# A change to a kernel

A Trainium2 kernel in raw Bass. Each change is traced through the code before it is run; then its result is given, and at the end why.

## The inputs

From the reference program:

~~~python
D_MODEL = 1024
BATCH = 1
SEQ = 2048
DEPTH = 1
CHUNK = 64
MEM_LEN = 256
D_CONV = 3 * D_MODEL // 8
CONV_K = 31
D_POOL = 3 * D_MODEL // 8
POOL_WINDOWS = (2, 4, 8, 16)
N_POOL_GROUPS = len(POOL_WINDOWS)
POOL_GROUP = D_POOL // N_POOL_GROUPS
D_MEM = D_MODEL - D_CONV - D_POOL
N_MEM_HEADS = 4
MEM_HEAD_DIM = D_MEM // N_MEM_HEADS
D_MIX = D_CONV + D_POOL + D_MEM
D_IN = 2 * D_CONV + D_POOL + D_MEM
D_FF = 11 * D_MODEL // 4
FFN_K = 3
LN_EPS = 1e-5
DEEPNORM_ALPHA = (2.0 * DEPTH) ** 0.25
DEEPNORM_BETA = (8.0 * DEPTH) ** -0.25
kernel_name = "hybrid_conv_pool_memxattn_deepnorm_encoder"
_drawn_inputs = setup_inputs
def setup_inputs(seed: int = 0) -> dict:
    key = jax.random.key(seed)
    ks = jax.random.split(key, 24)
    f32 = jnp.float32
    nrm = lambda k, shape, s: jax.random.normal(k, shape, f32) * s
    L = DEPTH
    return {
        "x": nrm(ks[0], (BATCH, SEQ, D_MODEL), 1.0),
        "mem": nrm(ks[1], (BATCH, MEM_LEN, D_MODEL), 1.0),
        "ln0_g": 1.0 + nrm(ks[2], (D_MODEL,), 0.02),
        "ln0_b": nrm(ks[3], (D_MODEL,), 0.02),
        "w_in": nrm(ks[4], (L, D_MODEL, D_IN), D_MODEL ** -0.5),
        "conv_w": nrm(ks[5], (L, CONV_K, D_CONV), CONV_K ** -0.5),
        "conv_b": nrm(ks[6], (L, D_CONV), 0.02),
        "conv_ln_g": 1.0 + nrm(ks[7], (L, D_CONV), 0.02),
        "conv_ln_b": nrm(ks[8], (L, D_CONV), 0.02),
        "pool_w": nrm(ks[9], (L, N_POOL_GROUPS, POOL_GROUP, POOL_GROUP), POOL_GROUP ** -0.5),
        "pool_scale": 1.0 + nrm(ks[10], (L, D_POOL), 0.1),
        "w_mk": nrm(ks[11], (L, D_MODEL, D_MEM), D_MODEL ** -0.5),
        "w_mv": nrm(ks[12], (L, D_MODEL, D_MEM), D_MODEL ** -0.5 * DEEPNORM_BETA),
        "w_out": nrm(ks[13], (L, D_MIX, D_MODEL), D_MIX ** -0.5 * DEEPNORM_BETA),
        "ln1_g": 1.0 + nrm(ks[14], (L, D_MODEL), 0.02),
        "ln1_b": nrm(ks[15], (L, D_MODEL), 0.02),
        "w_up": nrm(ks[16], (L, D_MODEL, 2 * D_FF), D_MODEL ** -0.5),
        "ffn_conv_w": nrm(ks[17], (L, FFN_K, 2 * D_FF), FFN_K ** -0.5),
        "ffn_conv_b": nrm(ks[18], (L, 2 * D_FF), 0.02),
        "w_down": nrm(ks[19], (L, D_FF, D_MODEL), D_FF ** -0.5 * DEEPNORM_BETA),
        "ln2_g": 1.0 + nrm(ks[20], (L, D_MODEL), 0.02),
        "ln2_b": nrm(ks[21], (L, D_MODEL), 0.02),
    }
def setup_inputs(seed=0):
    import zlib
    import numpy as np
    out = dict(_drawn_inputs(seed))
    spreads = {}
    factors = {'mem': 3.846,
     'ln0_g': 2.669,
     'ln0_b': 2.992,
     'conv_b': 7.414,
     'conv_ln_g': 40.429,
     'conv_ln_b': 44.094,
     'w_mk': 4.455,
     'w_mv': 3.731,
     'ln1_g': 2.757,
     'ln1_b': 2.748,
     'ffn_conv_b': 6.926,
     'ln2_g': 8.744,
     'ln2_b': 8.128}
    for name, (base, spread) in spreads.items():
        noise = np.random.default_rng([zlib.crc32(name.encode()), seed]).standard_normal(out[name].shape)
        drawn = base * np.exp(spread * noise) if base else spread * noise
        out[name] = __import__('jax').numpy.asarray(drawn.astype(out[name].dtype))
    for name, factor in factors.items():
        out[name] = (out[name] * factor).astype(out[name].dtype)
    return out
~~~

## The kernel

This version passes the check below. Parts that the changes do not touch are left out, as marked.

~~~python
import concourse.bass as bass
from concourse import mybir
from contextlib import ExitStack
F32 = mybir.dt.float32
F32R = mybir.dt.float32r
ACT = mybir.ActivationFunctionType
ALU = mybir.AluOpType
AX = mybir.AxisListType
P = 128
D = 1024
SEQ = 2048
KT = D // P
D_CONV = D_POOL = 3 * D // 8
CONV_K = 31
POOL_WINDOWS = (2, 4, 8, 16)
POOL_GROUP = D_POOL // len(POOL_WINDOWS)
HEADS = 4
D_MEM = D - D_CONV - D_POOL
HEAD_DIM = D_MEM // HEADS
MEM = 256
D_IN = 2 * D_CONV + D_POOL + D_MEM
D_FF = 11 * D // 4
FFB = D_FF // P
CT = D_CONV // P
QT = D_MEM // P
JT = D_IN // P
ALPHA = 2.0 ** 0.25
EPS = 1e-5
SCALE = HEAD_DIM ** -0.5
def exact_parts(hi_w, lo_w, hi_x, lo_x):
    return ((hi_w, hi_x), (hi_w, lo_x), (lo_w, hi_x))
def build_identity(nc, pool, ident, sem):
    pool.memset(ident[:, :], 0.0).then_inc(sem, 1)
    pool.wait_ge(sem, 1)
    pool.affine_select(out=ident[:, :], in_=ident[:, :], compare_op=ALU.not_equal, fill=1.0, base=0,
                       pattern=[[-1, P]], channel_multiplier=1).then_inc(sem, 1)
def rstd_on_pool(pool, st, half, step):
    n = step[1]
    pool.tensor_tensor(st[:, 13:14], st[:, 13:14], half[:, 1:2], ALU.add).then_inc(step[0], 1)
# ... lines 40 to 43 left out
    return pool.tensor_scalar(st[:, 15:16], st[:, 12:13], st[:, 14:15], -1.0, ALU.mult, ALU.mult)
POOL_ROWS = []
for _g, _w in enumerate(POOL_WINDOWS):
    _c = _g * POOL_GROUP
    while _c < (_g + 1) * POOL_GROUP:
        _p = _c % P
        _n = min((_g + 1) * POOL_GROUP - _c, P - _p, {0: 128, 32: 32, 64: 64, 96: 32}[_p])
        POOL_ROWS.append((_c // P, _p, _n, _w))
        _c += _n
def input_phase(nc, a, x0_d, mix_d):
    CH = 512
    NCH = SEQ // CH
# ... lines 56 to 61 stand in the diff
        w_hi = sb("win_hi", [P, KT, D_IN], F32R)
        w_lo = sb("win_lo", [P, KT, D_IN], F32R)
        xt_hi = sb("x0t_hi", [P, KT, CH], F32R)
# ... lines 65 to 71 stand in the diff
        qb = sb("q_out", [P, QT, CH])
        g_b = sb("ln0_gb", [P, 2, D])
        cw = sb("conv_w", [P, CT, CONV_K])
        cb = sb("conv_b", [P, CT])
        ident = sb("ident0", [P, P])
        half = sb("rstd_consts0", [P, 2])
        st = sb("ln0_stats", [P, TT, 16])
        rc = sb("pool_recip", [P, CT, PH])
        rw = sb("pool_recip_full", [P, CT, PH])
        ptmp = sb("pool_head", [P, CT, PH])
        tp = ctx.enter_context(nc.psum_tensor("tp0", [P, 2, 512], F32))
        wb = ctx.enter_context(nc.psum_tensor("wb0", [P, 6, 512], F32))
        x_loaded = [sem(f"x_loaded{i}") for i in range(2)]
        raw_loaded = [sem(f"win_loaded{i}") for i in range(2)]
        consts = sem("consts0")
        gb_loaded = sem("gb0_loaded")
        ident_ok = sem("ident0_ok")
        win_hi = sem("win_hi_done")
        win_lo = sem("win_lo_done")
        ln_stats = sem("ln0_stats_done")
        ln_var = sem("ln0_var")
        half_ok = sem("half0_ok")
        pchain = sem("pool_chain0")
        x0_norm = sem("x0_norm_done")
        x0_ready = sem("x0_ready")
        x0_stored = [sem(f"x0_stored{i}") for i in range(TT)]
        tp_ready = sem("x0t_psum")
        hi_done = sem("x0t_hi_done")
        lo_done = sem("x0t_lo_done")
# ... lines 101 to 109 stand in the diff
        order = [v for t in range(CT) for v in (t, CT + t)] + list(range(2 * CT, JT))
        def load_x(sp, c, u):
            if not (isinstance(c, int) and c * TT + u < 2):
                sp.wait_ge(x0_norm, c * TT + u - 1)
            sp.dma_start(xs[:, u % 2, :], a["x"][bass.ds(c * CH + u * P, P), :]).then_inc(x_loaded[u % 2], 16)
        def store_x0(sp, c, u):
# ... lines 116 to 130 stand in the diff
            load_x(sp, 0, 1)
            sp.dma_start(g_b[:, 0, :], a["ln0_g"].rearrange("(o n) -> o n", o=1).to_broadcast((P, D))).then_inc(gb_loaded, 16)
            sp.dma_start(g_b[:, 1, :], a["ln0_b"].rearrange("(o n) -> o n", o=1).to_broadcast((P, D))).then_inc(gb_loaded, 16)
            load_x(sp, 0, 2)
            load_x(sp, 0, 3)
            sp.dma_start(cw[:, :, :], a["conv_w"]).then_inc(consts, 16)
            sp.dma_start(cb[:, :], a["conv_b"]).then_inc(consts, 16)
            for k in range(KT):
                if k >= 2:
                    sp.wait_ge(win_lo, k - 1)
# ... lines 141 to 154 stand in the diff
            build_identity(nc, pool, ident, ident_ok)
            pool.memset(half[:, 0:1], -0.5).then_inc(half_ok, 1)
            pool.memset(half[:, 1:2], EPS).then_inc(half_ok, 1)
            pool.wait_ge(half_ok, 2)
            with pool.Fori(0, NCH) as c:
                step = [pchain, 0]
                for u in range(TT):
                    pool.wait_ge(ln_var, c * TT + u + 1)
                    rstd_on_pool(pool, st[:, u, :], half, step).then_inc(ln_stats, 1)
# ... lines 164 to 182 stand in the diff
                    for k in range(KT):
                        pairs = exact_parts(w_hi[:, k, cols], w_lo[:, k, cols], xt_hi[:, k, :], xt_lo[:, k, :])
                        for i, (w, x) in enumerate(pairs):
# ... lines 186 to 193 stand in the diff
                act.wait_ge(ln_stats, c * TT + u + 1)
                if not isinstance(c, int):
# ... lines 196 to 208 stand in the diff
                        ins = act.activation(vg[:, 0, j, 0:CH], src, ACT.Copy)
                    elif j < 2 * CT:
                        ins = act.activation(vg[:, 1, j - CT, 0:CH], src, ACT.Sigmoid)
                    elif j < 3 * CT:
                        ins = act.activation(pin[:, j - 2 * CT, PH:PH + CH], src, ACT.Copy)
                    else:
# ... lines 215 to 232 stand in the diff
            def link(ins):
                made[0] += 1
                ins.then_inc(chain, 1)
                dve.wait_ge(chain, made[0])
            def reset():
                dve.sem_clear(chain)
                made[0] = 0
            def stats(c, u):
                dve.wait_ge(x_loaded[u % 2], 16 * (c * (TT // 2) + u // 2 + 1))
                dve.bn_stats(st[:, u, 0:6], xs[:, u % 2, 0:512])
                link(dve.bn_stats(st[:, u, 6:12], xs[:, u % 2, 512:1024]))
                dve.bn_aggr(st[:, u, 12:14], st[:, u, 0:12]).then_inc(ln_var, 1)
            def affine(c, u):
                dve.wait_ge(x0_norm, c * TT + u + 1)
                link(dve.tensor_tensor(x0[:, u, :], x0[:, u, :], g_b[:, 0, :], ALU.mult))
                dve.tensor_tensor(x0[:, u, :], x0[:, u, :], g_b[:, 1, :], ALU.add).then_inc(x0_ready, 1)
            def layer_norm(c):
                stats(c, 0)
                for u in range(1, TT):
# ... lines 252 to 317 stand in the diff
                link(dve.memset(rc[p:p + n, t, :], 1.0 / w))
                for i in range(w - 1):
# ... lines 320 to 339 stand in the diff
    TT = CH // P
    MT = MEM // P
    with ExitStack() as ctx:
        sb = lambda n, s, d=F32: ctx.enter_context(nc.sbuf_tensor(n, s, d))
        sem = lambda n: ctx.enter_context(nc.semaphore(n))
        wo_hi = sb("wout_hi", [P, KT, D], F32R)
        wo_lo = sb("wout_lo", [P, KT, D], F32R)
        mx_hi = sb("mix_hi", [P, 2, KT, CH], F32R)
        mx_lo = sb("mix_lo", [P, 2, KT, CH], F32R)
# ... lines 349 to 368 left out
        ident = sb("ident1", [P, P])
# ... lines 370 to 372 left out
        ps_s = ctx.enter_context(nc.psum_tensor("scores_ps", [P, 2, 512], F32))
        ps_t = ctx.enter_context(nc.psum_tensor("probT_ps", [P, 2, 512], F32))
        ps_o = ctx.enter_context(nc.psum_tensor("attn_ps", [P, 512], F32))
        ps_m = ctx.enter_context(nc.psum_tensor("moment_ps", [P, 512], F32))
        ps_y = ctx.enter_context(nc.psum_tensor("y_ps", [P, 2, 512], F32))
        consts = sem("consts1")
        ident_ok = sem("ident1_ok")
# ... lines 380 to 428 left out
        chain = sem("dve_chain1")
# ... lines 430 to 439 left out
        fold_pairs = {ci: [di for di in range(CT) if any(
            g * POOL_GROUP < (ci + 1) * P and (g + 1) * POOL_GROUP > ci * P and
            g * POOL_GROUP < (di + 1) * P and (g + 1) * POOL_GROUP > di * P for g in range(len(POOL_WINDOWS)))]
            for ci in range(CT)}
        pool_blocks = []
        for g in range(len(POOL_WINDOWS)):
# ... lines 446 to 450 left out
        def load_chunk(sp, c, s):
            sp.dma_start(mc[:, s, :, :], mix_d[:, bass.ds(c * CH, CH)].rearrange("(k p) s -> p k s", p=P)).then_inc(mc_loaded[s], 16)
        def store_x1(sp, c, u):
            sp.wait_ge(x1_ready, c * TT + u + 1)
            sp.dma_start(x1_d[bass.ds(c * CH + u * P, P), :], r1[:, u, :]).then_inc(x1_stored[u], 16)
        def load_x0(sp, c, u):
            if not (isinstance(c, int) and c == 0):
                sp.wait_ge(y_used, 2 * ((c - 1) * TT + u) + 2)
            sp.dma_start(xr[:, u, :], x0_d[bass.ds(c * CH + u * P, P), :]).then_inc(x_loaded[u], 16)
        @block.sync
        def _(sp):
# ... lines 462 to 464 left out
            sp.dma_start(g_b[:, 0, :], a["ln1_g"].rearrange("(o n) -> o n", o=1).to_broadcast((P, D))).then_inc(consts, 16)
            sp.dma_start(g_b[:, 1, :], a["ln1_b"].rearrange("(o n) -> o n", o=1).to_broadcast((P, D))).then_inc(consts, 16)
            sp.dma_start(cln[:, 0, :], a["conv_ln_g"]).then_inc(consts, 16)
            sp.dma_start(cln[:, 1, :], a["conv_ln_b"]).then_inc(consts, 16)
            sp.dma_start(psc[:, :], a["pool_scale"]).then_inc(consts, 16)
# ... lines 470 to 482 left out
            def turn_over(c, s, first=False, last=False):
                if not first:
                    if not (isinstance(c, int) and c == 1):
# ... lines 486 to 495 left out
            with sp.Fori(1, NCH // 2 - 1) as h:
                turn_over(h * 2, 0)
                turn_over(h * 2 + 1, 1)
            turn_over(NCH - 2, 0, last=True)
            turn_over(NCH - 1, 1, last=True)
            store_x1(sp, NCH - 2, 1)
            store_x1(sp, NCH - 1, 0)
            store_x1(sp, NCH - 1, 1)
            for s in x1_stored:
                sp.wait_ge(s, 16 * NCH)
        @block.gpsimd
        def _(pool):
            build_identity(nc, pool, ident, ident_ok)
            pool.memset(ones[:, :], 1.0 / D_CONV).then_inc(ident_ok, 1)
# ... lines 510 to 512 left out
            with pool.Fori(0, NCH) as c:
# ... lines 514 to 519 left out
        def _(pe):
            def scores(c, u):
# ... lines 522 to 524 left out
                cols = slice(u * P, (u + 1) * P)
                for t in range(QT):
                    kh = kt_hi[:, t, :, :].rearrange("p h m -> p (h m)")
                    kl = kt_lo[:, t, :, :].rearrange("p h m -> p (h m)")
                    for i, (w, x) in enumerate(exact_parts(q_hi[:, t, cols], q_lo[:, t, cols], kh, kl)):
# ... lines 530 to 534 left out
            def turn(c, u):
                pe.wait_ge(s_norm, c * TT + u + 1)
                for b in range(2):
                    if u > 0:
                        pe.wait_ge(t_lo, 2 * (c * TT + u) + b - 1)
                    for i in range(4):
                        n = 4 * b + i
                        last = pe.transpose(ps_t[:, b, i * P:(i + 1) * P], prob[:, u, n * P:(n + 1) * P], ident[:, :])
                    last.then_inc(t_ready, 1)
# ... lines 544 to 546 left out
            def attend(c):
                pe.wait_ge(t_lo, 2 * TT * (c + 1))
                for t in range(QT):
                    n = 0
                    for h in (2 * t, 2 * t + 1):
                        for m in range(MT):
                            b = h * MT + m
                            for w, x in exact_parts(v_hi[:, m, h, :], v_lo[:, m, h, :], pt_hi[:, b, :], pt_lo[:, b, :]):
# ... lines 555 to 557 left out
            def project(c, s, n):
                u, b = n // 2, n % 2
                if n == 0:
                    pe.wait_ge(o_lo, c + 1)
                    pe.wait_ge(c_lo, c + 1)
                    pe.wait_ge(p_l, c + 1)
                if not (isinstance(c, int) and 2 * TT * c + n < 2):
                    pe.wait_ge(y_used, 2 * TT * c + n - 1)
                tok, cols = slice(u * P, (u + 1) * P), slice(b * 512, (b + 1) * 512)
                for k in range(KT):
                    for i, (w, x) in enumerate(exact_parts(mx_hi[:, s, k, tok], mx_lo[:, s, k, tok], wo_hi[:, k, cols], wo_lo[:, k, cols])):
                        last = pe.matmul(ps_y[:, b, :], w, x, start=(k == 0 and i == 0), stop=(k == KT - 1 and i == 2))
                last.then_inc(y_ready, 1)
            pe.wait_ge(ident_ok, 3)
# ... lines 572 to 588 left out
            for ci in range(CT):
                for b in range(2):
                    n = 0
                    ds_ = fold_pairs[ci]
                    for di in ds_:
                        rows = (pw_hi[:, di, ci * P:(ci + 1) * P], pw_lo[:, di, ci * P:(ci + 1) * P])
# ... lines 595 to 601 left out
            def chunk(c, s, before):
                def unit(n):
                    if before is not None:
                        project(before, 1 - s, n)
                scores(c, 0)
                mean(c)
                unit(0)
                scores(c, 1)
                unit(1)
                variance(c)
                turn(c, 0)
                unit(2)
                turn(c, 1)
                unit(3)
                attend(c)
# ... lines 617 to 624 left out
        def _(act):
            def query_hi(c, s):
                act.wait_ge(mc_loaded[s], 16 * (c // 2 + 1) if isinstance(c, int) else 8 * (c - s) + 16)
                act.wait_ge(s_ready, c * TT)
                act.activation(q_hi[:, :, :], mc[:, s, 2 * CT:KT, :], ACT.Copy).then_inc(q_h, 1)
            def pooled_hi(c, s):
                if not (isinstance(c, int) and c < 2):
                    act.wait_ge(y_ready, (c - 1) * 2 * TT)
                act.activation(mx_hi[:, s, CT:2 * CT, :], mc[:, s, CT:2 * CT, :], ACT.Copy).then_inc(p_h, 1)
            def exps(c, u):
                act.wait_ge(s_max, c * TT + u + 1)
                act.wait_ge(t_ready, 2 * TT * c)
                for h in range(HEADS):
                    last = act.activation(prob[:, u, h * MEM:(h + 1) * MEM], ps_s[:, h // 2, (h % 2) * MEM:(h % 2 + 1) * MEM], ACT.Exp,
                                          bias=sm[:, u, HEADS + h:HEADS + h + 1], scale=SCALE, accum_out=sm[:, u, 2 * HEADS + h:2 * HEADS + h + 1])
# ... lines 640 to 643 left out
            def deviation(c):
                act.wait_ge(c_var, c + 1)
                act.wait_ge(c_scl, c)
                act.activation(crs[:, :], ps_m[:, CH:2 * CH], ACT.Sqrt, bias=eps[:, :]).then_inc(c_std, 1)
            def swish(c, s):
# ... lines 649 to 653 left out
                act.activation(mx_hi[:, s, 0:CT, :], csq[:, :, :], ACT.Copy).then_inc(c_hi, 1)
            def turned_hi(c, u):
                for b in range(2):
# ... lines 657 to 659 left out
                    act.activation(pt_hi[:, 4 * b:4 * b + 4, u * P:(u + 1) * P], ps_t[:, b, :].rearrange("p (k t) -> p k t", k=4), ACT.Copy).then_inc(t_hi, 1)
            def attn_hi(c, s):
                act.wait_ge(o_ready, c + 1)
                act.activation(mx_hi[:, s, 2 * CT:KT, :], ps_o[:, :].rearrange("p (t s) -> p t s", t=QT), ACT.Copy).then_inc(o_hi, 1)
            def norm(c, u):
                act.wait_ge(ln_stats, c * TT + u + 1)
                act.activation(r1[:, u, :], r1[:, u, :], ACT.Identity, bias=st[:, u, 15:16], scale=st[:, u, 14:15]).then_inc(ln_norm, 1)
            act.wait_ge(land[0], 16)
            act.activation(memT_hi, r_memT, ACT.Copy).then_inc(prep_hi, 1)
            act.wait_ge(land[1], 16)
            act.activation(wk_hi, r_wk, ACT.Copy).then_inc(prep_hi, 1)
            act.wait_ge(land[2], 16)
            act.activation(wv_hi, r_wv, ACT.Copy).then_inc(prep_hi, 1)
            for k in range(KT):
                act.wait_ge(wo_land[k % 2], 16 * (k // 2 + 1))
                act.activation(wo_hi[:, k, :], r1[:, k % 2, :], ACT.Copy).then_inc(wo_h, 1)
# ... lines 676 to 689 left out
            act.activation(pw_hi, r_pw, ACT.Copy).then_inc(prep_hi, 1)
            for n in range(2 * CT):
                ci, b = n // 2, n % 2
                act.wait_ge(fold_mm, 2 * CT)
                src = (ps_y[:, 0, :], ps_y[:, 1, :], ps_o[:, :], ps_m[:, :], ps_s[:, 0, :], ps_s[:, 1, :])[n]
                act.activation(wo_hi[:, CT + ci, b * 512:(b + 1) * 512], src, ACT.Copy).then_inc(fold_hi, 1)
            def chunk(c, s, before, before2, after=True):
                if before2 is not None:
                    norm(before2, 1)
                exps(c, 0)
                squares(c, s)
                if after:
                    query_hi(c + 1, 1 - s)
                exps(c, 1)
                turned_hi(c, 0)
                deviation(c)
                if before is not None:
                    norm(before, 0)
                swish(c, s)
                pooled_hi(c, s)
                turned_hi(c, 1)
                attn_hi(c, s)
# ... lines 712 to 724 left out
        def _(dve):
            made = [0]
            def link(ins):
                made[0] += 1
                ins.then_inc(chain, 1)
                dve.wait_ge(chain, made[0])
            def reset():
                dve.sem_clear(chain)
                made[0] = 0
            def query_lo(c, s):
                dve.wait_ge(q_h, c + 1)
                dve.tensor_tensor(q_lo[:, :, :], mc[:, s, 2 * CT:KT, :], q_hi[:, :, :].bitcast(F32), ALU.subtract).then_inc(q_l, 1)
                link(dve.tensor_tensor(csum[:, 0, :], mc[:, s, 0, :], mc[:, s, 1, :], ALU.add))
                dve.tensor_tensor(csum[:, 0, :], csum[:, 0, :], mc[:, s, 2, :], ALU.add).then_inc(c_sum, 1)
            def pooled_lo(c, s):
                dve.wait_ge(p_h, c + 1)
                dve.tensor_tensor(mx_lo[:, s, CT:2 * CT, :], mc[:, s, CT:2 * CT, :], mx_hi[:, s, CT:2 * CT, :].bitcast(F32), ALU.subtract).then_inc(p_l, 1)
            def maxima(c, u):
                dve.wait_ge(s_ready, c * TT + u + 1)
                link(dve.tensor_reduce(sm[:, u, 0:HEADS], ps_s[:, :, :].rearrange("p t (h m) -> p (t h) m", m=MEM), AX.X, ALU.max))
                dve.tensor_scalar(sm[:, u, HEADS:2 * HEADS], sm[:, u, 0:HEADS], -SCALE, None, ALU.mult).then_inc(s_max, 1)
# ... lines 746 to 752 left out
            def deviations(c, s):
                dve.wait_ge(c_mean, c + 1)
                mean = ps_m[:, 0:CH].rearrange("p (o s) -> p o s", o=1).to_broadcast((P, CT, CH))
                dve.tensor_tensor(mc[:, s, 0:CT, :], mc[:, s, 0:CT, :], mean, ALU.subtract).then_inc(c_dev, 1)
            def square_sum(c):
                dve.wait_ge(c_sq, c + 1)
                link(dve.tensor_tensor(csum[:, 1, :], csq[:, 0, :], csq[:, 1, :], ALU.add))
                dve.tensor_tensor(csum[:, 1, :], csum[:, 1, :], csq[:, 2, :], ALU.add).then_inc(c_sum2, 1)
            def scale_conv(c, s):
# ... lines 762 to 764 left out
                dve.tensor_tensor(mc[:, s, 0:CT, :], mc[:, s, 0:CT, :], rstd, ALU.mult).then_inc(c_scl, 1)
            def conv_lo(c, s):
                dve.wait_ge(c_hi, c + 1)
                dve.tensor_tensor(mx_lo[:, s, 0:CT, :], csq[:, :, :], mx_hi[:, s, 0:CT, :].bitcast(F32), ALU.subtract).then_inc(c_lo, 1)
            def turned_lo(c, u):
                for b in range(2):
                    dve.wait_ge(t_hi, 2 * (c * TT + u) + b + 1)
                    part = (slice(None), slice(4 * b, 4 * b + 4), slice(u * P, (u + 1) * P))
                    dve.tensor_tensor(pt_lo[part], ps_t[:, b, :].rearrange("p (k t) -> p k t", k=4), pt_hi[part].bitcast(F32), ALU.subtract).then_inc(t_lo, 1)
            def attn_lo(c, s):
                dve.wait_ge(o_hi, c + 1)
                dve.tensor_tensor(mx_lo[:, s, 2 * CT:KT, :], ps_o[:, :].rearrange("p (t s) -> p t s", t=QT), mx_hi[:, s, 2 * CT:KT, :].bitcast(F32), ALU.subtract).then_inc(o_lo, 1)
            def residual(c, n):
# ... lines 778 to 783 left out
                dve.scalar_tensor_tensor(out=r1[:, u, cols], in0=xr[:, u, cols], scalar=ALPHA, in1=ps_y[:, b, :], op0=ALU.mult, op1=ALU.add).then_inc(y_used, 1)
# ... lines 785 to 789 left out
            def affine(c, u):
                dve.wait_ge(ln_norm, c * TT + u + 1)
                link(dve.tensor_tensor(r1[:, u, :], r1[:, u, :], g_b[:, 0, :], ALU.mult))
                dve.tensor_tensor(r1[:, u, :], r1[:, u, :], g_b[:, 1, :], ALU.add).then_inc(x1_ready, 1)
# ... lines 794 to 797 left out
            for n, (lo, raw, hi) in enumerate(((memT_lo, r_memT, memT_hi), (wk_lo, r_wk, wk_hi), (wv_lo, r_wv, wv_hi))):
                dve.wait_ge(prep_hi, n + 1)
                dve.tensor_tensor(lo, raw, hi.bitcast(F32), ALU.subtract).then_inc(prep_lo, 1)
            for k in range(KT):
                dve.wait_ge(wo_h, k + 1)
                dve.tensor_tensor(wo_lo[:, k, :], r1[:, k % 2, :], wo_hi[:, k, :].bitcast(F32), ALU.subtract).then_inc(wo_l, 1)
            dve.wait_ge(prep_zero, 6)
            for t in range(QT):
                dve.wait_ge(prep_ev, t + 1)
                for h in range(2):
                    r = slice(h * HEAD_DIM, (h + 1) * HEAD_DIM)
                    dve.tensor_tensor(kt_lo[r, t, h, :], ps_s[r, t, 0:MEM], kt_hi[r, t, h, :].bitcast(F32), ALU.subtract).then_inc(kv_lo, 1)
            for t in range(MT):
                dve.wait_ge(prep_ev, QT + t + 1)
                for h in range(2):
                    src = ps_t[:, t, 0:D_MEM].rearrange("p (a b d) -> p a b d", a=2, b=2)[:, :, h, :]
                    o = slice(h * HEAD_DIM, (h + 1) * HEAD_DIM)
                    dst = v_lo[:, t, :, :].rearrange("p (a b) d -> p a b d", b=2)[:, :, h, o]
                    hi = v_hi[:, t, :, :].rearrange("p (a b) d -> p a b d", b=2)[:, :, h, o]
                    dve.tensor_tensor(dst, src, hi.bitcast(F32), ALU.subtract).then_inc(kv_lo, 1)
            dve.wait_ge(land[3], 16 * len(pool_blocks))
            dve.wait_ge(consts, 80)
# ... lines 820 to 823 left out
            dve.tensor_tensor(pw_lo, r_pw, pw_hi.bitcast(F32), ALU.subtract).then_inc(prep_lo, 1)
            for n in range(2 * CT):
                ci, b = n // 2, n % 2
                dve.wait_ge(fold_hi, n + 1)
                src = (ps_y[:, 0, :], ps_y[:, 1, :], ps_o[:, :], ps_m[:, :], ps_s[:, 0, :], ps_s[:, 1, :])[n]
                part = (slice(None), CT + ci, slice(b * 512, (b + 1) * 512))
                dve.tensor_tensor(wo_lo[part], src, wo_hi[part].bitcast(F32), ALU.subtract).then_inc(fold_lo, 1)
            def chunk(c, s, before, before2, after=True):
                maxima(c, 0)
                deviations(c, s)
                if before2 is not None:
                    affine(before2, 1)
                normalise(c, 0)
                if before is not None:
                    residual(before, 0)
                maxima(c, 1)
                square_sum(c)
                if after:
                    query_lo(c + 1, 1 - s)
                normalise(c, 1)
                if before is not None:
                    residual(before, 1)
                    statistics(before, 0)
                turned_lo(c, 0)
                scale_conv(c, s)
                if before is not None:
                    affine(before, 0)
                    residual(before, 2)
                turned_lo(c, 1)
                conv_lo(c, s)
                pooled_lo(c, s)
                if before is not None:
                    residual(before, 3)
                    statistics(before, 1)
                attn_lo(c, s)
# ... lines 859 to 861 left out
            dve.wait_ge(chain, made[0])
            reset()
            with dve.Fori(1, NCH // 2 - 1) as h:
                chunk(h * 2, 0, h * 2 - 1, h * 2 - 2)
                chunk(h * 2 + 1, 1, h * 2, h * 2 - 1)
                dve.wait_ge(chain, made[0])
# ... lines 868 to 879 left out
def ffn_phase(nc, a, x1_d, out):
    HT = SEQ // 2
    NT = HT // P
    NC = HT // 512
    with ExitStack() as ctx:
        sb = lambda n, s, d=F32: ctx.enter_context(nc.sbuf_tensor(n, s, d))
        sem = lambda n: ctx.enter_context(nc.semaphore(n))
        xt_hi = sb("x1t_hi", [P, KT, HT], F32R)
        xt_lo = sb("x1t_lo", [P, KT, HT], F32R)
# ... lines 889 to 906 left out
        ident = sb("ident2", [P, P])
# ... lines 908 to 911 left out
        consts = sem("consts2")
        gb_loaded = sem("gb2_loaded")
        ident_ok = sem("ident2_ok")
        x_loaded = [sem(f"x1_loaded{i}") for i in range(2)]
        x_scaled = sem("x1_scaled")
        tp_ready = sem("x1t_psum")
# ... lines 918 to 923 left out
        evac = [sem("gate_evac"), sem("value_evac")]
        tap0 = [sem("gate_tap0"), sem("value_tap0")]
        conv_done = [sem("gate_conv"), sem("value_conv")]
# ... lines 927 to 942 left out
        chain = sem("dve_chain2")
# ... lines 944 to 946 left out
        def _(sp):
            def load_w(s, i, which):
                sp.wait_ge(wlo[which], s)
                if which == DOWN:
                    src = a["w_down"][bass.ds(i * P, P), :]
                else:
                    src = a["w_up"][bass.ds((which * FFB + i) * P, P), :]
                sp.dma_start(raw[:, which, :], src).then_inc(raw_loaded[which], 16)
            sp.dma_start(fw[:, :, :, :], a["ffn_conv_w"]).then_inc(consts, 16)
# ... lines 956 to 958 left out
            def store(hf, t):
                at = hf * HT + t * P
# ... lines 961 to 987 left out
        def _(pool):
# ... lines 989 to 1000 left out
        def _(pe):
            def turn(hf):
                pe.wait_ge(evac[GATE], hf * FFB)
                pe.wait_ge(evac[VALUE], hf * FFB)
                for t in range(NT):
                    pe.wait_ge(x_loaded[t % 2], 16 * (hf * (NT // 2) + t // 2 + 1))
                    for b in range(2):
                        if t > 1:
                            pe.wait_ge(xlo, 2 * (hf * NT + t) + b - 3)
                        for i in range(4):
                            k = 4 * b + i
                            last = pe.transpose(ps_u[:, t % 2, b * 512 + i * P:b * 512 + (i + 1) * P], xs[:, t % 2, k * P:(k + 1) * P], ident[:, :])
                        last.then_inc(tp_ready, 1)
                pe.wait_ge(xlo, 2 * NT * (hf + 1))
# ... lines 1015 to 1056 left out
        def _(act):
            def weights_hi(s, which):
                act.wait_ge(raw_loaded[which], 16 * (s + 1))
                if which == GATE:
                    act.wait_ge(up_done, 4 * s - 2)
                    dst = wg_hi[:, :, :].rearrange("p k c -> p (k c)")
                elif which == VALUE:
                    act.wait_ge(up_done, 4 * s)
                    dst = wv_hi[:, :, :].rearrange("p k c -> p (k c)")
                else:
                    act.wait_ge(down_done, NT * s)
                    dst = wd_hi[:, :]
# ... lines 1069 to 1132 left out
        def _(dve):
            made = [0]
            def link(ins):
                made[0] += 1
                ins.then_inc(chain, 1)
                dve.wait_ge(chain, made[0])
# ... lines 1139 to 1142 left out
            def weights_lo(s, which):
                dve.wait_ge(whi[which], s + 1)
                lo, hi = ((wg_lo, wg_hi), (wv_lo, wv_hi), (wd_lo, wd_hi))[which]
                if which == DOWN:
                    lo, hi = lo[:, :], hi[:, :]
                else:
                    lo, hi = lo[:, :, :].rearrange("p k c -> p (k c)"), hi[:, :, :].rearrange("p k c -> p (k c)")
                dve.tensor_tensor(lo, raw[:, which, :], hi.bitcast(F32), ALU.subtract).then_inc(wlo[which], 1)
            def conv(s, i, which):
                dve.wait_ge(tap0[which], s + 1)
                link(dve.scalar_tensor_tensor(out=cv[:, which, :], in0=ub[:, which, 1:1 + HT], scalar=fw[:, which, bass.ds(i, 1), 1],
                                              in1=cv[:, which, :], op0=ALU.mult, op1=ALU.add))
                dve.scalar_tensor_tensor(out=cv[:, which, :], in0=ub[:, which, 2:2 + HT], scalar=fw[:, which, bass.ds(i, 1), 2],
                                         in1=cv[:, which, :], op0=ALU.mult, op1=ALU.add).then_inc(conv_done[which], 1)
# ... lines 1157 to 1163 left out
            def add(hf, s, t):
# ... lines 1165 to 1198 left out
            for hf in range(2):
# ... lines 1200 to 1202 left out
                for t in range(NT):
                    for b in range(2):
                        dve.wait_ge(xhi, 2 * (hf * NT + t) + b + 1)
                        part = (slice(None), slice(4 * b, 4 * b + 4), slice(t * P, (t + 1) * P))
# ... lines 1207 to 1239 left out
def build(nc, a, out):
    x0_d = nc.dram_tensor("x0_scratch", (SEQ, D), F32).ap()
    mix_d = nc.dram_tensor("mix_scratch", (D, SEQ), F32).ap()
# ... lines 1243 to 1282 left out
~~~

## The check

Each version is built for the chip and then run in the instruction-level simulator with its race detector on. The run must end, and the outputs must be finite and agree with the reference within bounds. A version can fail by a data race, a semaphore race, a deadlock, NaN or inf, wrong values, a read of memory that it has not written, or a refusal by the build. The simulator fills memory that was never written with NaN and refuses most reads of bytes that still belong to an earlier tile. The race detector takes semaphore waits and drains, with what follows from them, as order. Queue order serves between TensorE's matmuls and transposes, except in the row-tile case below; on another engine it does not order a compute instruction's write after an earlier compute instruction's read, whatever the distance. It also counts as data races, when nothing orders them, two engines on one PSUM bank and 32-partition quadrant, reads included; two matmuls from different row tiles of one tiling mode into one bank and quadrant; and two Pool instructions in which different Q7 cores both read or both write the same 16 partitions, the cores being counted from each operand's start partition. A wait on an engine's compute instruction covers its earlier compute instructions. Most reads of SBUF or PSUM bytes last written under another tensor's name are refused, padding included.

## Change 1, to the kernel above

~~~diff
--- before.py
+++ after.py
@@ -56,6 +56,9 @@
     TT = CH // P
     HALO = CONV_K - 1
     PH = max(POOL_WINDOWS)
+    DT = CT - 1
+    RING = 4
+    GATE_AT, LOW_AT = 9, 12
     with ExitStack() as ctx:
         sb = lambda n, s, d=F32: ctx.enter_context(nc.sbuf_tensor(n, s, d))
         sem = lambda n: ctx.enter_context(nc.semaphore(n))
@@ -65,7 +68,12 @@
         xt_lo = sb("x0t_lo", [P, KT, CH], F32R)
         xs = sb("x_in", [P, 2, D])
         x0 = sb("x0", [P, TT, D])
-        glu = sb("glu", [P, CT, HALO + CH])
+        glu = sb("glu", [P, DT, HALO + CH])
+        glt_hi = sb("glu_last_hi", [P, HALO + CH], F32R)
+        glt_lo = sb("glu_last_lo", [P, HALO + CH], F32R)
+        diag = sb("tap_diag", [P, RING, 2, P], F32R)
+        cwt_hi = sb("tap_hi", [P, CONV_K], F32R)
+        cwt_lo = sb("tap_lo", [P, CONV_K])
         vg = sb("val_gate", [P, 2, CT, PH + CH])
         cp = sb("conv_pool", [P, 2, CT * CH])
         pin = sb("pool_in", [P, CT, PH + CH])
@@ -101,9 +109,19 @@
         proj = sem("proj_done")
         evac = sem("proj_evac")
         conv_done = sem("conv_done")
+        taps_hi = sem("taps_hi_done")
+        taps_lo = sem("taps_lo_done")
+        diag_ready = sem("diag_ready")
+        last_gated = sem("glu_last_done")
+        glt_hi_done = sem("glu_last_hi_done")
+        glt_lo_done = sem("glu_last_lo_done")
+        halo_hi = sem("halo_hi_done")
+        tap_mm = sem("tap_mm_done")
+        last_conv = sem("last_conv_done")
         pool_done = sem("pool_done")
         conv_stored = sem("conv_stored")
         pool_stored = sem("pool_stored")
+        last_stored = sem("last_conv_stored")
         q_stored = sem("q_stored")
         chain = sem("dve_chain0")
         block = ctx.enter_context(nc.Block())
@@ -116,15 +134,17 @@
             sp.wait_ge(x0_ready, c * TT + u + 1)
             sp.dma_start(x0_d[bass.ds(c * CH + u * P, P), :], x0[:, u, :]).then_inc(x0_stored[u], 16)
         def store_mix(sp, c):
-            at = c * CH
+            at = c * CH if isinstance(c, int) else sp.snap(c * CH)
             def rows(r, n):
                 return mix_d[r:r + n * P, bass.ds(at, CH)].rearrange("(t p) s -> p t s", p=P)
-            sp.wait_ge(conv_done, CT * (c + 1))
-            sp.dma_start(rows(0, CT), cp[:, 0, :].rearrange("p (t s) -> p t s", t=CT)).then_inc(conv_stored, 16)
+            sp.wait_ge(conv_done, DT * (c + 1))
+            sp.dma_start(rows(0, DT), cp[:, 0, 0:DT * CH].rearrange("p (t s) -> p t s", t=DT)).then_inc(conv_stored, 16)
             sp.wait_ge(evac, JT * (c + 1))
             sp.dma_start(rows(D_CONV + D_POOL, QT), qb[:, :, :]).then_inc(q_stored, 16)
             sp.wait_ge(pool_done, c + 1)
             sp.dma_start(rows(D_CONV, CT), cp[:, 1, :].rearrange("p (t s) -> p t s", t=CT)).then_inc(pool_stored, 16)
+            sp.wait_ge(last_conv, c + 1)
+            sp.dma_start(mix_d[DT * P:D_CONV, bass.ds(at, CH)], cp[:, 0, DT * CH:]).then_inc(last_stored, 16)
         @block.sync
         def _(sp):
             load_x(sp, 0, 0)
@@ -141,14 +161,22 @@
                 sp.dma_start(cp[:, k % 2, 0:D_IN], a["w_in"][k * P:(k + 1) * P, :]).then_inc(raw_loaded[k % 2], 16)
             for u in range(TT):
                 store_x0(sp, 0, u)
-            with sp.Fori(0, NCH - 1) as c:
-                for u in range(TT):
-                    load_x(sp, c + 1, u)
+            load_x(sp, 1, 0)
+            load_x(sp, 1, 1)
+            def around(c, more):
+                load_x(sp, c + 1, 2)
+                load_x(sp, c + 1, 3)
                 for u in range(TT):
                     store_x0(sp, c + 1, u)
+                if more:
+                    load_x(sp, c + 2, 0)
+                    load_x(sp, c + 2, 1)
                 store_mix(sp, c)
+            with sp.Fori(0, NCH - 2) as c:
+                around(c, True)
+            around(NCH - 2, False)
             store_mix(sp, NCH - 1)
-            for s in x0_stored + [conv_stored, pool_stored, q_stored]:
+            for s in x0_stored + [conv_stored, pool_stored, q_stored, last_stored]:
                 sp.wait_ge(s, 16 * NCH)
         @block.gpsimd
         def _(pool):
@@ -164,19 +192,31 @@
                 pool.sem_clear(pchain)
         @block.tensor
         def _(pe):
-            def chunk(c):
-                for u in range(TT):
+            def turn(c, n):
+                u, b = n // 2, n % 2
+                if b == 0:
                     pe.wait_ge(x0_ready, c * TT + u + 1)
-                    for b in range(2):
-                        if u > 0:
-                            pe.wait_ge(lo_done, c * 2 * TT + 2 * u + b - 1)
-                        for i in range(4):
-                            k = 4 * b + i
-                            last = pe.transpose(tp[:, b, i * P:(i + 1) * P], x0[:, u, k * P:(k + 1) * P], ident[:, :])
-                        last.then_inc(tp_ready, 1)
+                if n >= 2:
+                    pe.wait_ge(lo_done, c * 2 * TT + n - 1)
+                for i in range(4):
+                    k = 4 * b + i
+                    last = pe.transpose(tp[:, b, i * P:(i + 1) * P], x0[:, u, k * P:(k + 1) * P], ident[:, :])
+                last.then_inc(tp_ready, 1)
+            def last_tile_conv(c, k):
+                if k == 0:
+                    pe.wait_ge(glt_lo_done, c + 1)
+                    pe.wait_ge(evac, c * JT + 6)
+                pe.wait_ge(diag_ready, c * CONV_K + k + 1)
+                d_hi, d_lo = diag[:, k % RING, 0, :], diag[:, k % RING, 1, :]
+                for i, (w, x) in enumerate(exact_parts(d_hi, d_lo, glt_hi[:, k:k + CH], glt_lo[:, k:k + CH])):
+                    last = pe.matmul(wb[:, 5, :], w, x, start=(k == 0 and i == 0), stop=(k == CONV_K - 1 and i == 2))
+                last.then_inc(tap_mm, 1)
+            def project(c):
                 pe.wait_ge(lo_done, 2 * TT * (c + 1))
                 pe.wait_ge(win_lo, KT)
                 for n, j in enumerate(order):
+                    if n == 5:
+                        pe.wait_ge(last_conv, c)
                     if n >= 6:
                         pe.wait_ge(evac, c * JT + n - 5)
                     cols = slice(j * P, (j + 1) * P)
@@ -186,8 +226,17 @@
                             last = pe.matmul(wb[:, n % 6, :], w, x, start=(k == 0 and i == 0), stop=(k == KT - 1 and i == 2))
                     last.then_inc(proj, 1)
             pe.wait_ge(ident_ok, 2)
-            with pe.Fori(0, NCH) as c:
-                chunk(c)
+            for n in range(2 * TT):
+                turn(0, n)
+            with pe.Fori(0, NCH - 1) as c:
+                project(c)
+                for n in range(2 * TT):
+                    turn(c + 1, n)
+                    for k in range(4 * n, min(4 * n + 4, CONV_K)):
+                        last_tile_conv(c, k)
+            project(NCH - 1)
+            for k in range(CONV_K):
+                last_tile_conv(NCH - 1, k)
         @block.scalar
         def _(act):
             def norm(c, u):
@@ -196,13 +245,15 @@
                     act.wait_ge(x0_stored[u], 16 * c)
                     act.wait_ge(tp_ready, 2 * TT * c)
                 act.activation(x0[:, u, :], xs[:, u % 2, :], ACT.Identity, bias=st[:, u, 15:16], scale=st[:, u, 14:15]).then_inc(x0_norm, 1)
-            def split_hi(c):
-                for n in range(2 * TT):
-                    u, b = n // 2, n % 2
-                    act.wait_ge(tp_ready, 2 * TT * c + n + 1)
-                    act.activation(xt_hi[:, 4 * b:4 * b + 4, u * P:(u + 1) * P], tp[:, b, :].rearrange("p (k t) -> p k t", k=4), ACT.Copy).then_inc(hi_done, 1)
+            def split_hi(c, n):
+                u, b = n // 2, n % 2
+                act.wait_ge(tp_ready, 2 * TT * c + n + 1)
+                act.activation(xt_hi[:, 4 * b:4 * b + 4, u * P:(u + 1) * P], tp[:, b, :].rearrange("p (k t) -> p k t", k=4), ACT.Copy).then_inc(hi_done, 1)
             def evacuate(c):
+                act.wait_ge(pool_done, c)
                 for n, j in enumerate(order):
+                    if n == 2 * CT:
+                        last_tile_hi(c)
                     act.wait_ge(proj, c * JT + n + 1)
                     src = wb[:, n % 6, :]
                     if j < CT:
@@ -215,18 +266,48 @@
                         act.wait_ge(q_stored, 16 * c)
                         ins = act.activation(qb[:, j - 3 * CT, :], src, ACT.Copy)
                     ins.then_inc(evac, 1)
+            def tap_matrix(c, k):
+                if k < RING:
+                    act.wait_ge(tap_mm, c * CONV_K)
+                else:
+                    act.wait_ge(tap_mm, c * CONV_K + k - RING + 1)
+                act.activation(diag[:, k % RING, 0, :], ident[:, :], ACT.Copy, scale=cwt_hi[:, k:k + 1].bitcast(F32))
+                act.activation(diag[:, k % RING, 1, :], ident[:, :], ACT.Copy, scale=cwt_lo[:, k:k + 1]).then_inc(diag_ready, 1)
+            def last_tile_hi(c):
+                act.wait_ge(last_gated, c + 1)
+                act.wait_ge(halo_hi, c + 1)
+                act.activation(glt_hi[:, HALO:HALO + CH], vg[:, 0, DT, 0:CH], ACT.Copy).then_inc(glt_hi_done, 1)
+            def last_tile_out(c):
+                act.wait_ge(tap_mm, (c + 1) * CONV_K)
+                act.wait_ge(last_stored, 16 * c)
+                act.activation(cp[:, 0, DT * CH:], wb[:, 5, :], ACT.Identity, bias=cb[:, DT:DT + 1]).then_inc(last_conv, 1)
+                act.activation(glt_hi[:, 0:HALO], glt_hi[:, CH:CH + HALO].bitcast(F32), ACT.Copy).then_inc(halo_hi, 1)
             for u in range(TT):
                 norm(0, u)
-            split_hi(0)
+            for n in range(2 * TT):
+                split_hi(0, n)
             for k in range(KT):
                 act.wait_ge(raw_loaded[k % 2], 16 * (k // 2 + 1))
                 act.activation(w_hi[:, k, :], cp[:, k % 2, 0:D_IN], ACT.Copy).then_inc(win_hi, 1)
+            act.wait_ge(consts, 32)
+            act.activation(cwt_hi[:, :], cw[:, DT, :], ACT.Copy).then_inc(taps_hi, 1)
+            act.wait_ge(taps_lo, 1)
+            act.wait_ge(ident_ok, 2)
             with act.Fori(0, NCH - 1) as c:
                 for u in range(TT):
                     norm(c + 1, u)
                 evacuate(c)
-                split_hi(c + 1)
+                for k in range(RING):
+                    tap_matrix(c, k)
+                for n in range(2 * TT):
+                    split_hi(c + 1, n)
+                    for k in range(RING + 4 * n, min(RING + 4 * n + 4, CONV_K)):
+                        tap_matrix(c, k)
+                last_tile_out(c)
             evacuate(NCH - 1)
+            for k in range(CONV_K):
+                tap_matrix(NCH - 1, k)
+            last_tile_out(NCH - 1)
         @block.vector
         def _(dve):
             made = [0]
@@ -252,66 +333,77 @@
                     stats(c, u)
                     affine(c, u - 1)
                 affine(c, TT - 1)
-            def split_lo(c):
-                for n in range(2 * TT):
-                    u, b = n // 2, n % 2
-                    dve.wait_ge(hi_done, 2 * TT * c + n + 1)
-                    part = (slice(None), slice(4 * b, 4 * b + 4), slice(u * P, (u + 1) * P))
-                    dve.tensor_tensor(xt_lo[part], tp[:, b, :].rearrange("p (k t) -> p k t", k=4), xt_hi[part].bitcast(F32), ALU.subtract).then_inc(lo_done, 1)
+            def split_lo(c, n):
+                u, b = n // 2, n % 2
+                dve.wait_ge(hi_done, 2 * TT * c + n + 1)
+                part = (slice(None), slice(4 * b, 4 * b + 4), slice(u * P, (u + 1) * P))
+                dve.tensor_tensor(xt_lo[part], tp[:, b, :].rearrange("p (k t) -> p k t", k=4), xt_hi[part].bitcast(F32), ALU.subtract).then_inc(lo_done, 1)
             conv_of = lambda t: cp[:, 0, t * CH:(t + 1) * CH]
             def gate(c, t):
                 dve.wait_ge(evac, c * JT + 2 * t + 2)
                 link(dve.tensor_tensor(glu[:, t, HALO:HALO + CH], vg[:, 0, t, 0:CH], vg[:, 1, t, 0:CH], ALU.mult))
-            def conv(tiles):
-                at = made[0]
-                n = len(tiles)
+            def last_tile_gate(c):
+                dve.wait_ge(evac, c * JT + 2 * CT)
+                dve.tensor_tensor(vg[:, 0, DT, 0:CH], vg[:, 0, DT, 0:CH], vg[:, 1, DT, 0:CH], ALU.mult).then_inc(last_gated, 1)
+            def last_tile_lo(c):
+                dve.wait_ge(glt_hi_done, c + 1)
+                dve.tensor_tensor(glt_lo[:, HALO:HALO + CH], vg[:, 0, DT, 0:CH], glt_hi[:, HALO:HALO + CH].bitcast(F32), ALU.subtract).then_inc(glt_lo_done, 1)
+            def conv(c):
+                done = [0] * DT
                 for k in range(CONV_K):
-                    for i, t in enumerate(tiles):
+                    if k == GATE_AT:
+                        last_tile_gate(c)
+                    if k == LOW_AT:
+                        last_tile_lo(c)
+                    for t in range(DT):
                         src = glu[:, t, k:k + CH]
                         if k == 0:
                             ins = dve.tensor_scalar(conv_of(t), src, cw[:, t, 0:1], cb[:, t:t + 1], ALU.mult, ALU.add)
                         else:
-                            dve.wait_ge(chain, at + (k - 1) * n + i + 1)
+                            dve.wait_ge(chain, done[t])
                             ins = dve.scalar_tensor_tensor(out=conv_of(t), in0=src, scalar=cw[:, t, k:k + 1], in1=conv_of(t), op0=ALU.mult, op1=ALU.add)
                         if k < CONV_K - 1:
+                            made[0] += 1
+                            done[t] = made[0]
                             ins.then_inc(chain, 1)
                         else:
                             ins.then_inc(conv_done, 1)
-                made[0] = at + (CONV_K - 1) * n
-            def pool(c):
-                s_a, s_b = vg[:, 0, :, :], vg[:, 1, :, :]
-                L = PH + CH
-                dve.wait_ge(evac, c * JT + 3 * CT)
-                sums, src, shift = {}, pin[:, :, :], 1
-                sub = lambda x, t0, lo, hi: x[:, t0:CT, lo:hi]
-                dve.wait_ge(pool_stored, 16 * c)
-                for lvl, w in enumerate(POOL_WINDOWS):
-                    t0 = min(t for t, _, _, ww in POOL_ROWS if ww >= w)
-                    dst = (s_a, s_b)[lvl % 2]
-                    link(dve.tensor_tensor(sub(dst, t0, w - 1, L), sub(src, t0, w - 1, L), sub(src, t0, w - 1 - shift, L - shift), ALU.add))
-                    for t, p, n, ww in POOL_ROWS:
-                        if ww != w:
-                            continue
-                        r = slice(p, p + n)
-                        dve.tensor_tensor(ptmp[r, t, :], dst[r, t, PH:2 * PH], rc[r, t, :], ALU.mult)
-                        last = dve.scalar_tensor_tensor(out=cp[r, 1, t * CH + PH:(t + 1) * CH], in0=dst[r, t, 2 * PH:], scalar=1.0 / w,
-                                                        in1=pin[r, t, 2 * PH:], op0=ALU.mult, op1=ALU.subtract)
-                    src, shift = dst, w
+            sums = (vg[:, 0, :, :], vg[:, 1, :, :])
+            part = lambda x, t0, lo, hi: x[:, t0:CT, lo:hi]
+            def pool_level(c, lvl):
+                w = POOL_WINDOWS[lvl]
+                L, shift = PH + CH, w // 2
+                if lvl == 0:
+                    dve.wait_ge(evac, c * JT + 3 * CT)
+                    dve.wait_ge(pool_stored, 16 * c)
+                t0 = min(t for t, _, _, ww in POOL_ROWS if ww >= w)
+                src = pin[:, :, :] if lvl == 0 else sums[(lvl - 1) % 2]
+                dst = sums[lvl % 2]
+                link(dve.tensor_tensor(part(dst, t0, w - 1, L), part(src, t0, w - 1, L), part(src, t0, w - 1 - shift, L - shift), ALU.add))
+                for t, p, n, ww in POOL_ROWS:
+                    if ww != w:
+                        continue
+                    r = slice(p, p + n)
+                    dve.tensor_tensor(ptmp[r, t, :], dst[r, t, PH:2 * PH], rc[r, t, :], ALU.mult)
+                    last = dve.scalar_tensor_tensor(out=cp[r, 1, t * CH + PH:(t + 1) * CH], in0=dst[r, t, 2 * PH:], scalar=1.0 / w,
+                                                    in1=pin[r, t, 2 * PH:], op0=ALU.mult, op1=ALU.subtract)
+                return last
+            def pool_end(last):
                 link(last)
                 link(dve.tensor_copy(rc[:, :, :], rw[:, :, :]))
                 dve.tensor_tensor(cp[:, 1, :].rearrange("p (t s) -> p t s", t=CT)[:, :, 0:PH], ptmp[:, :, :], pin[:, :, PH:2 * PH], ALU.subtract).then_inc(pool_done, 1)
                 link(dve.tensor_copy(pin[:, :, 0:PH], pin[:, :, CH:CH + PH]))
-            def chunk_rest(c):
+            def convs(c):
                 dve.wait_ge(conv_stored, 16 * c)
-                gate(c, 0)
-                gate(c, 1)
-                conv([0, 1])
-                gate(c, 2)
-                conv([2])
-                dve.wait_ge(conv_done, CT * (c + 1))
+                for t in range(DT):
+                    gate(c, t)
+                conv(c)
+                dve.wait_ge(conv_done, DT * (c + 1))
                 link(dve.tensor_copy(glu[:, :, 0:HALO], glu[:, :, CH:CH + HALO]))
-                pool(c)
             dve.memset(glu[:, :, 0:HALO], 0.0)
+            dve.memset(vg[:, 0, 0, 0:HALO], 0.0)
+            dve.tensor_copy(glt_lo[:, 0:HALO], vg[:, 0, 0, 0:HALO])
+            dve.tensor_copy(glt_hi[:, 0:HALO], vg[:, 0, 0, 0:HALO]).then_inc(halo_hi, 1)
             dve.memset(pin[:, :, 0:PH], 0.0)
             for t, p, n, w in POOL_ROWS:
                 dve.memset(rw[p:p + n, t, :], 1.0 / w)
@@ -320,20 +412,32 @@
                     dve.memset(rc[p:p + n, t, i:i + 1], 1.0 / (i + 1))
             dve.wait_ge(gb_loaded, 32)
             layer_norm(0)
-            split_lo(0)
+            for n in range(2 * TT):
+                split_lo(0, n)
             for k in range(KT):
                 dve.wait_ge(win_hi, k + 1)
                 dve.tensor_tensor(w_lo[:, k, :], cp[:, k % 2, 0:D_IN], w_hi[:, k, :].bitcast(F32), ALU.subtract).then_inc(win_lo, 1)
+            dve.wait_ge(taps_hi, 1)
+            dve.tensor_tensor(cwt_lo[:, :], cw[:, DT, :], cwt_hi[:, :].bitcast(F32), ALU.subtract).then_inc(taps_lo, 1)
             dve.wait_ge(consts, 32)
             dve.wait_ge(win_lo, KT)
             reset()
             with dve.Fori(0, NCH - 1) as c:
                 layer_norm(c + 1)
-                chunk_rest(c)
-                split_lo(c + 1)
+                convs(c)
+                for lvl in range(len(POOL_WINDOWS)):
+                    split_lo(c + 1, 2 * lvl)
+                    split_lo(c + 1, 2 * lvl + 1)
+                    last = pool_level(c, lvl)
+                pool_end(last)
+                dve.wait_ge(tap_mm, CONV_K * (c + 1))
+                link(dve.tensor_copy(glt_lo[:, 0:HALO], glt_lo[:, CH:CH + HALO].bitcast(F32)))
                 dve.wait_ge(chain, made[0])
                 reset()
-            chunk_rest(NCH - 1)
+            convs(NCH - 1)
+            for lvl in range(len(POOL_WINDOWS)):
+                last = pool_level(NCH - 1, lvl)
+            pool_end(last)
 def mixing_phase(nc, a, x0_d, mix_d, x1_d):
     CH = 256
     NCH = SEQ // CH
~~~

### Trace

1. Hunks in order.
- Constants: `DT` = 2, `RING` = 4, `GATE_AT` = 9, `LOW_AT` = 12.
- Buffers: `glu` drops to 2 tiles; `glt_hi`, `glt_lo`, `diag`, `cwt_hi`, `cwt_lo` are new.
- Semaphores: ten new ones, `taps_hi` to `last_conv`, plus `last_stored`.
- `store_mix`: conv rows split into tiles 0-1 and tile 2.
- SP loop: loads for chunk c+2 units 0 and 1 are hoisted before `store_mix(c)`.
- PE: transposes of c+1 interleave with 31 taps on `wb` bank 5.
- ACT: tap matrices, `last_tile_hi`, `last_tile_out`.
- DVE: `last_tile_gate`, `last_tile_lo`, pool levels interleaved with `split_lo`, new halo set-up.

2. Space, in bytes per partition. `w_hi`+`w_lo` 90112; `xt` pair 32768; `xs` 8192; `x0` 16384; `glu` 4336; `glt` pair 4336; `diag` 4096; `cwt` pair 248; `vg` 12672; `cp` 12288; `pin` 6336; `qb` 4096; `g_b` 8192; small buffers (`cw`, `cb`, `ident`, `half`, `st`, `rc`, `rw`, `ptmp`) 1728. The sum is 205784, rounded by small alignments, against about 208 KiB. About 7 KiB remains. PSUM stays at 2 + 6 banks.

3. SP order. `load_x(sp, 1, 0)` waits `x0_norm` 3 and `load_x(sp, 1, 1)` waits 4, both given by `norm(0, u)`. In trip 0, `load_x(1, 2)` waits 5, which needs `norm(1, 0)`; its stats use the load already issued. `load_x(2, 0)` waits 7 and `load_x(2, 1)` waits 8, reached before `store_mix(0)`. In trip c, `store_mix(c)` waits `last_conv` c+1; that needs PE taps and ACT of trip c, neither of which needs a load of c+2 beyond what is issued. The last, `around(2, False)`, loads only (3,2) and (3,3), (3,0) and (3,1) having been loaded in trip 1. No cycle shows.

4. Could PE overwrite bank 5 while ACT reads it? `last_tile_conv(c, 0)` waits `evac` 11c+6, which covers the read of n = 5. The next `project` at n = 5 waits `last_conv` c, that is 1 for c = 1. No other n below 11 maps to bank 5. `tap_mm` (c+1)*31 precedes the ACT read. Closed by `pe.wait_ge(last_conv, c)`.

5. The diag ring. Tap k of chunk c waits `tap_mm` 31c+k-3, so k = 4 waits 1, the use of slot 0 by tap 0. For k < 4, 31c covers the whole previous chunk. PE waits `diag_ready` 31c+k+1, and the increment on the second activation covers the first. In the interleaved loop ACT at n = 0 produces taps 4-7 after `split_hi(c+1, 0)`; PE does `turn(c+1, 0)` and then taps 0-3, so ACT runs ahead. At n = 7 PE handles 28-30, already produced by ACT at n = 6. No deadlock.

6. `tp` banks. `turn(c+1, n)` for n ≥ 2 waits `lo_done` 8(c+1)+n-1; n = 0 and 1 rest on `project(c)` having waited 8(c+1). DVE issues split pairs between pool levels, and each needs only `hi_done`. DVE reaches them after `convs(c)`, which needs `evac` 6 and `glt_hi_done`. ACT reaches `last_tile_hi` before evacuation n = 6, after its first six. `last_gated` comes at k = 9 of the conv, with no dependence on evacuations 7-11. This holds too.

7. `vg` and `pin`. ACT's writes of chunk c+1 wait `pool_done` c+1. The `pin` halo copy is issued after that increment; is it ordered with ACT's `pin` write? That write comes after `act.wait_ge(last_gated, c + 1)` of its chunk, given by a later DVE instruction. ACT's read of `vg[:, 0, DT]` is covered for DVE's pool writes by `dve.wait_ge(glt_hi_done, c + 1)`. The pool level at lvl 2 rewrites `sums[0]`, read unlinked at lvl 0; the link at lvl 1 covers those reads.

8. The `glt` halos after the first chunk. ACT copies `glt_hi` after `tap_mm` 31(c+1), so PE has finished. `last_tile_hi(c)` waits `halo_hi` c+1: one increment from DVE plus c from ACT, each needed. `glt_lo` is copied after the same `tap_mm` count and linked. The source columns 512-541 do not overlap 0-29. In-chunk `glt_lo` is written at column 30 onward, read by PE after `glt_lo_done`.

9. Operands. The tap weights are read after `act.wait_ge(consts, 32)`; `cwt_lo` after `taps_lo`; `ident` after `ident_ok` 2. Scale is a [P, 1] fp32 pointer, a form ScalarE takes. The conv chain `dve.wait_ge(chain, done[t])` names the previous tap of the same tile, and a wait covers earlier instructions.

10. The first writes of the halos, on DVE, in printed order:
`dve.memset(vg[:, 0, 0, 0:HALO], 0.0)`
`dve.tensor_copy(glt_lo[:, 0:HALO], vg[:, 0, 0, 0:HALO])`
`dve.tensor_copy(glt_hi[:, 0:HALO], vg[:, 0, 0, 0:HALO]).then_inc(halo_hi, 1)`.
Does anything order the copy's read of `vg` columns 0-29 after the memset's write? The memset has no `then_inc`, is not passed to `link`, and no `wait_ge` or drain lies between. The preceding `glu` memset has none either. The only increment, on `halo_hi`, comes after both reads, and no wait on it precedes them.

11. Can queue order stand in for it? The Trainium skill's VectorE page says the pipeline drain does not make a same-engine read after write safe: with no semaphore between two consecutive ops, a reader measured stale data. The adjacent copy into `glt_lo` is this case. The surrounding code agrees: `link(dve.memset(rc...))` stands before the overlapping `rc` memsets, and `link` sits between the two halves of `affine`. The pair is unordered on every schedule, since both are on the straight path before any loop.

12. What would a stale read give? Those `vg` bytes were never written before, so stale bytes could reach `glt_lo` and then all three products. That depends on how the simulator times data; the missing order itself does not.

13. Weighing. Space, bank 5, ring slots, `pin` and `vg` reuse and SP order all close. One fault remains: the unordered write and read of `vg[:, 0, 0, 0:30]` between adjacent DVE instructions at start-up, certain and met before any product. Stale data from the same bytes ranks behind it. The forecast is a data race reported on `val_gate`.

Verdict before the run: it fails with a data race (chance of passing: 12 in 100).

### Result

The version failed with a data race.

~~~text
RaceCondition: Single-core race (core 0)
READ(val_gate) without proper synchronization with prior op WRITE(val_gate) which is DVE instruction #2, but this READ is only synchronized with DVE instructions through #0.
Prior Instruction I-1733 : DVE Memset out=[dt.float32@val_gate_set:[[3168, 128], [1, 30]]] mode=Const constant=0 
Current Instruction I-1734 : DVE TensorCopy out=[dt.float32r@glu_last_lo_set:[[542, 128], [1, 30]]] in=[dt.float32@val_gate_set:[[3168, 128], [1, 30]]] 
~~~

## Trying a fix

Step 10 found it: I-1733 is the `memset` of `vg[:, 0, 0, 0:HALO]`, DVE instruction #2; I-1734 is the copy into `glt_lo`, synchronized only through #0. The repair is a counted wait between them, which also serves the second copy, into `glt_hi`.

~~~diff
--- before.py
+++ after.py
@@ -402,5 +402,5 @@
                 link(dve.tensor_copy(glu[:, :, 0:HALO], glu[:, :, CH:CH + HALO]))
             dve.memset(glu[:, :, 0:HALO], 0.0)
-            dve.memset(vg[:, 0, 0, 0:HALO], 0.0)
+            link(dve.memset(vg[:, 0, 0, 0:HALO], 0.0))
             dve.tensor_copy(glt_lo[:, 0:HALO], vg[:, 0, 0, 0:HALO])
             dve.tensor_copy(glt_hi[:, 0:HALO], vg[:, 0, 0, 0:HALO]).then_inc(halo_hi, 1)
~~~

`link` makes DVE wait for its own increment of `chain`, so both copies read finished zeros. `made[0]` rises with the semaphore, and later links count on from it until `reset()`, so the extra increment upsets no wait. No memory is added. ACT's first write of these `vg` columns follows `taps_lo`, after both copies. The risk left is a second fault that this early stop hid; the reuse of `vg`, `diag` and the halos recounts clean. Chance of passing: 86 in 100.

The patched version passed the check.

The run confirms that a counted wait on the `memset` ends the race and that no second fault lay behind it under this check; the patched version was not run on a chip. It cures the fault. Zeroing `glt_lo` and `glt_hi` from a constant tile filled and waited for earlier would serve too.

## Why change 1 failed

The checker takes only waits and drains as order for a VectorE read after write. Before the change the `glu` halo was zeroed directly and first read in `conv`, after many `link` waits, one in `gate` among them.

On a chip the automatic pipeline drain does not protect such a pair either: the Trainium skill's VectorE page gives stale reads measured on trn2. How many of the 30 elements would be stale was not run.

The trace in hindsight. The forecast was right. Steps 10 and 11 decided it, naming the exact pair and the absent wait.

False steps:
- Step 1, "ten new ones, `taps_hi` to `last_conv`, plus `last_stored`", is false only if read as ten and one more: that span is nine semaphores, ten with `last_stored`.
- Step 2, "small buffers ... 1728": they add to 372 + 12 + 512 + 8 + 256 + 3 × 192 = 1736, so the sum is 205792, not "205784". About 7,000 bytes remain, so the conclusion stands.
- Step 12, "`glt_lo` and then all three products": `exact_parts` puts `lo_x` in one pair, `(hi_w, lo_x)`, though all three accumulate in one bank.

The patched version has no other edit, so the race, step 12's stale bytes included, is gone there, and under the check the suspicions of steps 3 to 9 are closed.

To carry over. When a change adds code in which one VectorE instruction writes a region and a later one reads it, check that a semaphore wait or an explicit drain instruction orders the read after the write; adjacency on the DVE queue is not order.
